# A change to a kernel

A Trainium2 kernel in Tile. Each change is traced through the code before it is run; then its result is given, and at the end why.

## The inputs

From the reference program:

~~~python
D_MODEL = 1024
BATCH = 1
SEQ = 512
DEPTH = 1
MEM_LEN = 256
HG_HEADS = 4
HG_KEY_DIM = 128
HG_VAL_DIM = 128
HG_CHUNK = 64
HG_QK = HG_HEADS * HG_KEY_DIM
HG_V = HG_HEADS * HG_VAL_DIM
SB_HEADS = 8
SB_HEAD_DIM = 64
SB_W = SB_HEADS * SB_HEAD_DIM
SB_BLOCK = 128
XA_HEADS = 4
XA_HEAD_DIM = D_MODEL // XA_HEADS
XA_W = XA_HEADS * XA_HEAD_DIM
N_GROUPS = 4
EXPERTS_PER_GROUP = 4
N_EXPERTS = N_GROUPS * EXPERTS_PER_GROUP
TOP_K_INNER = 2
EXPERT_FF = 512
IN_SPLITS = (HG_QK, HG_QK, HG_V, HG_V, SB_W, SB_W, SB_W, D_MODEL, D_MODEL)
N_IN = HG_QK * 2 + HG_V * 2 + SB_W * 3 + D_MODEL * 2
LN_EPS = 1e-5
RMS_EPS = 1e-6
DN_ALPHA = (2 * DEPTH) ** 0.25
DN_BETA = (8 * DEPTH) ** -0.25
kernel_name = "hybrid_hgrn2_stickbreaking_hmoe_deepnorm"
_drawn_inputs = setup_inputs
def setup_inputs(seed: int = 0) -> dict:
    key = jax.random.key(seed)
    ks = jax.random.split(key, 32)
    f32 = jnp.float32
    def nrm(k, shape, scale):
        return jax.random.normal(k, shape, f32) * scale
    def gain(k, shape):
        return jnp.ones(shape, f32) + 0.02 * jax.random.normal(k, shape, f32)
    return {
        "x": nrm(ks[0], (BATCH, SEQ, D_MODEL), 1.0),
        "mem": nrm(ks[1], (BATCH, MEM_LEN, D_MODEL), 1.0),
        "ln_in_g": gain(ks[2], (D_MODEL,)),
        "ln_in_b": nrm(ks[3], (D_MODEL,), 0.02),
        "w_in": nrm(ks[4], (DEPTH, D_MODEL, N_IN), D_MODEL ** -0.5),
        "hg_lb_logits": nrm(ks[5], (DEPTH + 1, HG_QK), 0.1),
        "hg_norm_g": gain(ks[6], (DEPTH, HG_VAL_DIM)),
        "w_branch_a": nrm(ks[7], (DEPTH, HG_V, D_MODEL), HG_V ** -0.5 * DN_BETA),
        "w_branch_b": nrm(ks[8], (DEPTH, SB_W, D_MODEL), SB_W ** -0.5 * DN_BETA),
        "w_mix_out": nrm(ks[9], (DEPTH, D_MODEL, D_MODEL), D_MODEL ** -0.5 * DN_BETA),
        "ln1_g": gain(ks[10], (DEPTH, D_MODEL)),
        "ln1_b": nrm(ks[11], (DEPTH, D_MODEL), 0.02),
        "xa_wq": nrm(ks[12], (DEPTH, D_MODEL, XA_W), D_MODEL ** -0.5),
        "xa_wk": nrm(ks[13], (DEPTH, D_MODEL, XA_W), D_MODEL ** -0.5),
        "xa_wv": nrm(ks[14], (DEPTH, D_MODEL, XA_W), D_MODEL ** -0.5 * DN_BETA),
        "xa_wo": nrm(ks[15], (DEPTH, XA_W, D_MODEL), XA_W ** -0.5 * DN_BETA),
        "ln2_g": gain(ks[16], (DEPTH, D_MODEL)),
        "ln2_b": nrm(ks[17], (DEPTH, D_MODEL), 0.02),
        "router_wg": nrm(ks[18], (DEPTH, D_MODEL, N_GROUPS), D_MODEL ** -0.5),
        "router_bg": nrm(ks[19], (DEPTH, N_GROUPS), 0.01),
        "router_we": nrm(ks[20], (DEPTH, D_MODEL, N_EXPERTS), D_MODEL ** -0.5),
        "router_be": nrm(ks[21], (DEPTH, N_EXPERTS), 0.01),
        "moe_w1": nrm(ks[22], (DEPTH, N_EXPERTS, D_MODEL, EXPERT_FF), D_MODEL ** -0.5),
        "moe_w3": nrm(ks[23], (DEPTH, N_EXPERTS, D_MODEL, EXPERT_FF), D_MODEL ** -0.5),
        "moe_w2": nrm(ks[24], (DEPTH, N_EXPERTS, EXPERT_FF, D_MODEL), EXPERT_FF ** -0.5 * DN_BETA),
        "ln3_g": gain(ks[25], (DEPTH, D_MODEL)),
        "ln3_b": nrm(ks[26], (DEPTH, D_MODEL), 0.02),
    }
def setup_inputs(seed=0):
    import zlib
    import numpy as np
    out = dict(_drawn_inputs(seed))
    spreads = {}
    factors = {'hg_lb_logits': 4.735,
     'hg_norm_g': 27.669,
     'router_bg': 22.019,
     'router_be': 34.094,
     'ln3_g': 21.811,
     'ln3_b': 21.869}
    for name, (base, spread) in spreads.items():
        noise = np.random.default_rng([zlib.crc32(name.encode()), seed]).standard_normal(out[name].shape)
        drawn = base * np.exp(spread * noise) if base else spread * noise
        out[name] = __import__('jax').numpy.asarray(drawn.astype(out[name].dtype))
    for name, factor in factors.items():
        out[name] = (out[name] * factor).astype(out[name].dtype)
    return out
~~~

## The kernel

This version passes the check below. Parts that the changes do not touch are left out, as marked.

~~~python
from contextlib import ExitStack
import concourse.bass as bass
import concourse.tile as tile
from concourse import mybir
from concourse._compat import with_exitstack
F32 = mybir.dt.float32
F32R = mybir.dt.float32r
BF = mybir.dt.bfloat16
I8 = mybir.dt.int8
I32 = mybir.dt.int32
AF = mybir.ActivationFunctionType
ALU = mybir.AluOpType
AX = mybir.AxisListType
P = 128
T = 512
NT = 4
# ... lines 17 to 56 stand in the diff
                router_wg, router_bg, router_we, router_be, moe_w1, moe_w3, moe_w2, ln3_g, ln3_b, out,
                dbg=None, stop=None):
    nc = tc.nc
    ctx.enter_context(tc.manual_schedule())
    pp = ctx.enter_context(tc.tile_pool(name="pp", bufs=1))
    ps = ctx.enter_context(tc.tile_pool(name="ps", bufs=4, space=bass.MemoryType.PSUM))
    def tap(name, ap):
        if dbg and name in dbg:
            nc.sync.dma_start(dbg[name], ap)
# ... lines 66 to 72 stand in the diff
    q_i, q_f, q_q, q_g, q_qs, q_ks, q_vs = (block(w_in, c, 8) for c in (1024, 512, 0, 1536, 2048, 2560, 3072))
    q_ga = [block(w_in, c, 8) for c in (3584, 4096)]
    q_ba = [block(w_branch_a, c, 4) for c in (0, 512)]
    q_gb = [block(w_in, c, 8) for c in (4608, 5120)]
    q_bb = [block(w_branch_b, c, 4) for c in (0, 512)]
    q_mix, q_k = ([block(w, c, 8) for c in (0, 512)] for w in (w_mix_out, xa_wk))
    q_v = [block(xa_wv, 0, 8)]
    q_xq = [block(xa_wq, c, 8) for c in (0, 512)]
    q_v.append(block(xa_wv, 512, 8))
    q_wo = [block(xa_wo, c, 8) for c in (0, 512)]
    q_w1, q_w3, q_w2 = {}, {}, {}
    for e in range(17):
        if e < 16:
            q_w1[e], q_w3[e] = block(moe_w1[0, e], 0, 8), block(moe_w3[0, e], 0, 8)
        if e > 0:
            q_w2[e - 1] = [W.add(moe_w2[0, e - 1, k * P:(k + 1) * P].rearrange("(k p) n -> p k n", p=P))
                           for k in range(4)]
    def acc():
        return ps.tile([P, 512], F32, tag="acc", name=nc.get_next_instruction_name() + "_acc")
    def msp():
        return ps.tile([P, 512], F32, tag="ms", name=nc.get_next_instruction_name() + "_ms")
    def slot(i, shape, dt=F32, name=None):
        return pp.tile(shape, dt, tag=f"slot{i}", name=name)
    def work(name, shape, dt=F32, bufs=2):
        return pp.tile(shape, dt, tag=name, bufs=bufs, name=nc.get_next_instruction_name() + name)
    xres = pp.tile([P, NT, D], F32, name="xres")
    nc.sync.dma_start(xres[:, 0], x[0:P])
    gb_row = slot(4, [1, 2, D], name="gb_row")
    nc.scalar.dma_start(gb_row[:, 0], ln_in_g.unsqueeze(0))
    nc.scalar.dma_start(gb_row[:, 1], ln_in_b.unsqueeze(0))
    nc.scalar.dma_start(xres[:, 1], x[P:2 * P])
    ones = pp.tile([1, P], F32, name="ones")
    nc.vector.memset(ones, 1.0)
    gb_in = pp.tile([P, 2, D], F32, tag="gb", name="gb_in")
    for i in range(4):
        a = ps.tile([P, 512], F32, tag="acc", name=f"gbacc{i}")
        nc.tensor.matmul(a, ones, gb_row.rearrange("p a d -> p (a d)")[:, i * 512:(i + 1) * 512], start=True, stop=True)
        nc.scalar.copy(gb_in[:, i // 2, (i % 2) * 512:(i % 2 + 1) * 512], a)
    def row_bcast(ap, n):
        return bass.AP(tensor=ap.tensor, offset=ap.offset, ap=[[0, P], [1, n]])
    def load_gb(g, b):
        t = pp.tile([P, 2, D], F32, tag="gb", name=nc.get_next_instruction_name() + "gb")
# ... lines 115 to 122 stand in the diff
    nc.gpsimd.memset(ident, 1.0)
    nc.gpsimd.affine_select(ident, ident, pattern=[[-1, P]], compare_op=ALU.is_equal, fill=0.0, base=0,
                            channel_multiplier=1)
    mhalf = pp.tile([P, 16], F32, name="mhalf")
    nc.gpsimd.memset(mhalf, -0.5)
    lbl = pp.tile([P, 2, 4], F32, name="lbl")
    for r in range(2):
        nc.gpsimd.dma_start(lbl[:, r], hg_lb_logits[r].rearrange("(h p) -> p h", p=P))
    normg = pp.tile([P, P], F32, name="normg")
    nc.gpsimd.dma_start(normg, row_bcast(hg_norm_g, P))
    masks = pp.tile([P, 7, 64], I8, name="masks")
    nc.gpsimd.memset(masks, 1)
    for lv in range(7):
# ... lines 136 to 138 left out
        nc.gpsimd.affine_select(mk, mk, pattern=[[-2 * m, nb], [0, m]], compare_op=ALU.is_ge, fill=0.0, base=0,
                                channel_multiplier=1)
        nc.gpsimd.affine_select(mk, mk, pattern=[[2 * m, nb], [0, m]], compare_op=ALU.is_gt, fill=0.0, base=m,
                                channel_multiplier=-1)
    def mm3(o, lh, ll, rh, rl, start, stop):
        nc.tensor.matmul(o, lh, rh, start=start, stop=False)
        nc.tensor.matmul(o, lh, rl, start=False, stop=False)
        nc.tensor.matmul(o, ll, rh, start=False, stop=stop)
    def split(hi, lo, src):
        nc.scalar.copy(hi, src)
        nc.vector.tensor_tensor(lo, src, hi.bitcast(F32), op=ALU.subtract)
    side = []
    def tick(n=1.0):
        for s in list(side):
            s[1] -= n
            while s[1] <= 0:
                try:
                    s[1] += next(s[0]) or 1
# ... lines 157 to 164 stand in the diff
    def rsqrt(o, v):
        nc.gpsimd.tensor_tensor(o, v, mhalf[:, :v.shape[-1]], op=ALU.pow)
    def layer_norm(xt, gb):
        st = work("bnst", [P, 2, 6])
        for i in range(2):
            nc.vector.bn_stats(st[:, i], xt[:, i * 512:(i + 1) * 512])
        mv = work("bnmv", [P, 4])
        nc.vector.bn_aggr(mv[:, 0:2], st.rearrange("p a b -> p (a b)"))
        nc.vector.tensor_scalar(mv[:, 2:3], mv[:, 1:2], 1e-5, None, op0=ALU.add)
        rsqrt(mv[:, 3:4], mv[:, 2:3])
        nc.vector.scalar_tensor_tensor(xt, xt, mv[:, 0:1], gb[:, 0], op0=ALU.subtract, op1=ALU.mult)
        nc.vector.scalar_tensor_tensor(xt, xt, mv[:, 3:4], gb[:, 1], op0=ALU.mult, op1=ALU.add)
    def transposed(xt, hi, lo, t, nk=8):
        for q in range(nk // 4):
            p = msp()
            for i in range(4):
# ... lines 181 to 212 stand in the diff
            wh, wl = W.get(j)
            for m, a in enumerate(accs):
                for kk in range(2):
                    k = 2 * qi + kk
                    mm3(a[:, :n], wh[:, kk, m * P:(m + 1) * P], wl[:, kk, m * P:(m + 1) * P], xh(k), xl(k), k == 0,
                        k == 2 * len(qs) - 1)
# ... lines 219 to 224 stand in the diff
        return lambda k, t: ts[k // 4][:, k % 4, t * P:(t + 1) * P]
    def rows(ts):
        return lambda k: ts[k // 4][:, k % 4]
    V = slot(4, [P, NT, 512], name="hgV")
    def start_tile(t):
        transposed(xres[:, t], hTh, hTl, t)
# ... lines 231 to 237 stand in the diff
    lbm = pp.tile([P, 4], F32, name="lbm")
    nc.vector.tensor_tensor(lbm, lbl[:, 0], lbl[:, 1], op=ALU.max)
    nc.vector.tensor_tensor(lbl, lbl, lbm[:, None, :].to_broadcast([P, 2, 4]), op=ALU.subtract)
    nc.scalar.activation(lbl, lbl, AF.Exp)
    nc.vector.tensor_tensor(lbm, lbl[:, 0], lbl[:, 1], op=ALU.add)
    nc.vector.reciprocal(lbm, lbm)
    nc.vector.tensor_tensor(lb[:, 0:4], lbl[:, 0], lbm, op=ALU.mult)
    nc.vector.tensor_scalar(lb[:, 4:8], lb[:, 0:4], -1.0, 1.0, op0=ALU.mult, op1=ALU.add)
    FF = slot(5, [P, 4, T], name="hgF")
    K = slot(7, [P, 4, T], name="hgK")
    Q = slot(8, [P, 4, T], name="hgQ")
    ST = slot(9, [P, 4, 4, P], name="hgST")
    def ev_f(h, a):
        sg = work("w2k", [P, T], bufs=7)
        nc.scalar.activation(sg, a, AF.Sigmoid)
        nc.vector.tensor_scalar(FF[:, h], sg, lb[:, 4 + h:5 + h], lb[:, h:h + 1], op0=ALU.mult, op1=ALU.add)
        nc.vector.tensor_scalar(K[:, h], FF[:, h], -1.0, 1.0, op0=ALU.mult, op1=ALU.add)
    trans(q_f, rows(hTh), rows(hTl), ev_f)
    trans(q_q, rows(hTh), rows(hTl), lambda h, a: nc.scalar.copy(Q[:, h], a))
    tap("F", FF)
# ... lines 258 to 370 left out
    def stick():
        items = [(pr, e, b) for pr in range(4) for e in range(2) for b in range(4)]
        AT, wts, o = {}, {}, {}
        def weights(pr, e, b):
            es = slice(64 * e, 64 * e + 64)
# ... lines 376 to 384 left out
            nc.gpsimd.affine_select(kp[:, d], kp[:, d], pattern=[[-1, P]], compare_op=ALU.is_gt, fill=1.0,
                                    base=0, channel_multiplier=1)
            nc.gpsimd.affine_select(be[:, d], be[:, d], pattern=[[-1, P]], compare_op=ALU.is_gt, fill=0.0,
                                    base=0, channel_multiplier=1)
# ... lines 389 to 402 left out
        def values(pr, e):
            h = 2 * pr + e
            es = slice(64 * e, 64 * e + 64)
# ... lines 406 to 424 left out
    for cb in range(2):
# ... lines 426 to 428 left out
    for cb in range(2):
# ... lines 430 to 433 left out
    mTh = [slot(i, [P, 4, T], F32R, name=f"mTh{i}") for i in (4, 11)]
    mTl = [slot(i, [P, 4, T], F32R, name=f"mTl{i}") for i in (7, 12)]
    memt = slot(0, [P, 2, D], name="memt")
    nc.gpsimd.dma_start(memt, mem.rearrange("(t p) d -> p t d", p=P))
    for cb in range(2):
        def ev_b(m, a):
            g = gt[cb][:, m]
            nc.vector.tensor_tensor(g, g, a, op=ALU.mult)
            nc.vector.tensor_tensor(g, g, Y[cb][:, m], op=ALU.add)
            split(mTh[cb][:, m], mTl[cb][:, m], g)
        trans(q_bb[cb], lambda k: oTb_h[:, k], lambda k: oTb_l[:, k], ev_b)
    tap("m", mTh[0].bitcast(F32))
    gb1 = load_gb(ln1_g, ln1_b)
    def residual(cb):
        def ev(t, a):
            s = xres[:, t, cb * 512:(cb + 1) * 512]
            nc.vector.scalar_tensor_tensor(s, s, ALPHA, a, op0=ALU.mult, op1=ALU.add)
        return ev
    meTh = slot(9, [P, 8, 256], F32R, name="meTh")
    meTl = slot(10, [P, 8, 256], F32R, name="meTl")
    def mem_side():
        yield 4
        for t in range(2):
            transposed(memt[:, t], [meTh[:, 0:4], meTh[:, 4:8]], [meTl[:, 0:4], meTl[:, 4:8]], t)
            yield 2
# ... lines 459 to 468 stand in the diff
    VXh = slot(13, [P, 2, D], F32R, name="VXh")
    VXl = slot(8, [P, 2, D], F32R, name="VXl")
    x1h = [slot(i, [P, 4, T], F32R, name=f"x1h{i}") for i in (0, 1)]
    x1l = [slot(i, [P, 4, T], F32R, name=f"x1l{i}") for i in (2, 3)]
    def x1_side():
        yield 8
        for t in range(NT):
            transposed(xres[:, t], x1h, x1l, t)
            yield 4
    begin(x1_side())
    for cb in range(2):
        trans(q_k[cb], lambda k: meTh[:, k], lambda k: meTl[:, k],
              lambda m, a: split(KXh[:, 4 * cb + m], KXl[:, 4 * cb + m], a), n=256)
    def project_v(cb):
        cs = slice(cb * 512, (cb + 1) * 512)
        natural(q_v[cb], lambda k, t: meTh[:, k, t * P:(t + 1) * P], lambda k, t: meTl[:, k, t * P:(t + 1) * P],
                lambda t, a: split(VXh[:, t, cs], VXl[:, t, cs], a), tiles=range(2))
    project_v(0)
    finish()
    gb2 = load_gb(ln2_g, ln2_b)
# ... lines 489 to 497 left out
    def scores(h):
        pt = [msp(), msp()]
        for tp in range(2):
# ... lines 501 to 506 left out
            mx = work("xamx", [P, 8], bufs=4)
# ... lines 508 to 510 left out
            for u in range(2):
                us = slice(u * 256, (u + 1) * 256)
                nc.scalar.activation(ex[:, us], s[:, us], AF.Exp, bias=mx[:, 2 + u:3 + u], scale=1.0 / 16,
                                     accum_out=mx[:, 4 + u:5 + u])
# ... lines 515 to 525 left out
        for mc in range(2):
            hi = work("w2k", [P, T], F32R, bufs=7)
            lo = work("w2k", [P, T], F32R, bufs=7)
            split(hi, lo, pt[mc])
            PT[h].append((hi, lo))
        yield 2
    def attend(h):
        oX[h] = slot((4, 7, 11, 12)[h], [P, 2, 2, T], F32R, name=f"oX{h}")
        for vc in range(2):
            o = msp()
            c0 = h * 256 + vc * P
            for mc in range(2):
                mm3(o, VXh[:, mc, c0:c0 + P], VXl[:, mc, c0:c0 + P], *PT[h][mc], mc == 0, mc == 1)
            split(oX[h][:, 0, vc], oX[h][:, 1, vc], o)
            yield 1
    def cross(heads):
        for h in heads:
            yield from scores(h)
            yield from attend(h)
    project_q(0)
    begin(cross((0, 1)))
    project_q(1)
    finish()
    def cross2():
# ... lines 550 to 565 stand in the diff
        n = 1
        for d in shape:
            n *= d
        w = n if dt != BF else n // 2
        t = m13[:, used[0]:used[0] + w]
        used[0] += w
        t = t if dt == F32 else t.bitcast(dt)
        names = "abc"[:len(shape)]
        if len(shape) == 1:
            return t
        return t.rearrange(f"p ({' '.join(names)}) -> p {' '.join(names)}", **{n: d for n, d in zip(names, shape)})
    wr = take([8, 20], F32)
    nc.gpsimd.dma_start(wr[:, :, 0:4], router_wg[0].rearrange("(k p) n -> p k n", p=P))
    nc.gpsimd.dma_start(wr[:, :, 4:20], router_we[0].rearrange("(k p) n -> p k n", p=P))
    rbias = take([20], F32)
    nc.gpsimd.dma_start(rbias[:, 0:4], row_bcast(router_bg, 4))
    nc.gpsimd.dma_start(rbias[:, 4:20], row_bcast(router_be, 16))
# ... lines 583 to 589 stand in the diff
    nc.gpsimd.memset(ones_b, 1.0)
    tri_b = take([P], BF)
    nc.gpsimd.memset(tri_b, 1.0)
    nc.gpsimd.affine_select(tri_b, tri_b, pattern=[[1, P]], compare_op=ALU.is_gt, fill=0.0, base=0,
                            channel_multiplier=-1)
    cols_b = take([NT, 16, 8], BF)
    nc.gpsimd.iota(cols_b[:, :, :, 0], pattern=[[0, NT], [0, 16]], base=0, channel_multiplier=1,
# ... lines 597 to 605 stand in the diff
    NE = 16
    M12 = take([NT, 2, NE], F32)
    Mb = take([NT, NE], BF)
    pm = take([NT, NE], F32)
    rt = {}
    def route_in(t):
        nc.gpsimd.dma_start(x2d[t * P:(t + 1) * P], xres[:, t])
        for q in range(2):
            p = msp()
# ... lines 615 to 715 stand in the diff
    def turn_in(e):
        t = xgT[e % 2]
        for q in range(2):
            p = msp()
# ... lines 720 to 738 stand in the diff
        a = up(e, q_w1[e])
        sl = work("w2k", [P, T], bufs=7)
        nc.scalar.activation(sl, a, AF.Silu)
        b = up(e, q_w3[e])
        nc.vector.tensor_tensor(sl, sl, b, op=ALU.mult)
        return sl
    def turn_hidden(e, h):
        p = msp()
        for i in range(4):
            nc.tensor.transpose(p[:, i * P:(i + 1) * P], h[:, i * P:(i + 1) * P], ident)
        hT[e] = (work("w2k", [P, T], F32R, bufs=7), work("w2k", [P, T], F32R, bufs=7))
        split(*hT[e], p)
    def down(e):
        a = [acc(), acc()]
        hh, hl = hT.pop(e)
        for k, j in enumerate(q_w2[e]):
            wh, wl = W.get(j)
            for n in range(2):
# ... lines 757 to 769 stand in the diff
    blk = take([4, NE, 3])
    ev, bv, fl, cum = (blk[:, i] for i in range(4))
    nc.gpsimd.iota(ev, pattern=[[1, NE], [0, 3]], base=0, channel_multiplier=0, allow_small_or_imprecise_dtypes=True)
    nc.gpsimd.iota(bv, pattern=[[0, NE], [P, 3]], base=P, channel_multiplier=0, allow_small_or_imprecise_dtypes=True)
    nth = take([8])
    nc.gpsimd.iota(nth, pattern=[[1, 8]], base=1, channel_multiplier=0, allow_small_or_imprecise_dtypes=True)
    listed = take([2, 8])
    more = take([10], I32)
    def list_blocks():
        p = msp()
        for t in range(NT):
            nc.tensor.matmul(p[:, 0:NE], ones_b, Mb[:, t], start=t == 0, stop=t == NT - 1)
        cnt = work("rtL", [P, NE])
        nc.vector.tensor_copy(cnt, p[:, 0:NE])
        nc.vector.tensor_tensor(fl, cnt[:, :, None].to_broadcast([P, NE, 3]), bv, op=ALU.is_gt)
        f1, c1 = fl.rearrange("p a b -> p (a b)"), cum.rearrange("p a b -> p (a b)")
        nc.vector.tensor_tensor_scan(c1, f1, f1, 0.0, ALU.add, ALU.bypass)
        nc.vector.tensor_copy(more[:, 8:9], c1[:, 47:48])
        w = work("w2k", [P, 8, 48], bufs=7)
        hit = work("w2k", [P, 8, 48], bufs=7)
        nc.vector.tensor_tensor(hit, c1[:, None, :].to_broadcast([P, 8, 48]),
                                nth[:, :, None].to_broadcast([P, 8, 48]), op=ALU.is_equal)
        nc.vector.tensor_tensor(hit, hit, f1[:, None, :].to_broadcast([P, 8, 48]), op=ALU.mult)
        for i, v in enumerate((ev, bv)):
            nc.vector.tensor_tensor(w, hit, v.rearrange("p a b -> p (a b)")[:, None, :].to_broadcast([P, 8, 48]),
                                    op=ALU.mult)
            nc.vector.tensor_reduce(listed[:, i], w, op=ALU.add, axis=AX.X)
# ... lines 797 to 801 left out
    def one_block():
        nc.vector.tensor_copy(more[:, 0:1], listed[:, 0, 0:1])
        e = nc.sync.value_load(more[0:1, 0:1], min_val=0, max_val=NE - 1)
        eq = pp.tile([P, NE], F32, name="ob_eq", tag="rtL", bufs=2)
        nc.vector.tensor_scalar(eq, iota16, listed[:, 0, 0:1], None, op0=ALU.is_equal)
        s12 = slot(12, [P, 2, D], name="ob12")
        xo, xoT = s12[:, 0], s12[:, 1]
        t3 = work("w2k", [P, NT, 8, NE], bufs=7)
# ... lines 810 to 816 stand in the diff
                                eq[:, None, None, :].to_broadcast([P, NT, 8, NE]), op=ALU.mult)
        nc.vector.tensor_reduce(po[:, 16:48].rearrange("p (t c) -> p t c", c=8), t3, op=ALU.add, axis=AX.X)
        cb = work("oh2", [P, NT, 8], BF, bufs=1)
        nc.vector.tensor_copy(cb, po[:, 16:48].rearrange("p (t c) -> p t c", c=8))
        oh = work("sbk", [P, NT, P], BF)
# ... lines 822 to 831 stand in the diff
                                     bounds_check=T - 1, oob_is_err=False)
        for q in range(2):
            p = msp()
            for i in range(4):
                nc.tensor.transpose(p[:, i * P:(i + 1) * P], xo[:, (4 * q + i) * P:(4 * q + i + 1) * P], ident)
# ... lines 837 to 843 stand in the diff
            nc.sync.dma_start(w.rearrange("p (k n) -> p k n", n=src.shape[-1]), src)
            return w
        def dyn(w, r0, r1):
            return w[0, bass.ds(e, 1), r0:r1].rearrange("e (k p) n -> p (e k) n", p=P)
        hs = []
# ... lines 849 to 855 stand in the diff
                                     stop=k == 7)
            hs.append(a)
        h = work("w2k", [P, T], bufs=7)
        nc.scalar.activation(h, hs[0], AF.Silu)
        nc.vector.tensor_tensor(h, h, hs[1], op=ALU.mult)
        p = msp()
        for i in range(4):
            nc.tensor.transpose(p[:, i * P:(i + 1) * P], h[:, i * P:(i + 1) * P], ident)
        ht = work("w2k", [P, T], bufs=7)
# ... lines 865 to 877 stand in the diff
    for e in range(NE):
        if e == 2:
            list_blocks()
# ... lines 881 to 883 left out
        if e + 1 < NE:
# ... lines 885 to 888 left out
        if e + 2 < NE:
            gather(e + 2)
    down(NE - 1)
    gb3 = load_gb(ln3_g, ln3_b)
    for t in range(NT):
        y = slot((0, 1, 2, 3)[t], [P, 2, D], name=f"yt{t}")
        nc.sync.dma_start(y, yd.rearrange("(r n) d -> n r d", r=2)[t * P:(t + 1) * P])
        nc.vector.scalar_tensor_tensor(xres[:, t], xres[:, t], ALPHA, y[:, 0], op0=ALU.mult, op1=ALU.add)
        nc.vector.tensor_tensor(xres[:, t], xres[:, t], y[:, 1], op=ALU.add)
        layer_norm(xres[:, t], gb3)
        nc.scalar.dma_start(out[t * P:(t + 1) * P], xres[:, t])
# ... lines 900 to 903 left out
def kernel(**inputs):
# ... lines 905 to 911 left out
    for name in _INS:
        a = _np.ascontiguousarray(inputs[name])
        arrays[f"in_{name}_dram"] = a
        args.append(nc.dram_tensor(f"in_{name}_dram", a.shape, _mybir.dt.from_np(a.dtype), kind="ExternalInput").ap())
    for i, (shape, dtype) in enumerate(_OUTS):
        dt = _mybir.dt.from_np(_np.dtype(dtype))
        args.append(nc.dram_tensor(f"out_{i}_dram", shape, dt, kind="ExternalOutput").ap())
# ... lines 919 to 923 left out
~~~

## The check

Each version is built for the chip and then run in the instruction-level simulator with its race detector on. The run must end, and the outputs must be finite and agree with the reference within bounds. A version can fail by a data race, a semaphore race, a deadlock, NaN or inf, wrong values, a read of memory that it has not written, or a refusal by the build. The simulator fills memory that was never written with NaN and refuses most reads of bytes that still belong to an earlier tile. Tile gives a tile its slot at its first write; tiles of one tag take their slots in the order in which the code first writes them, while other ready work may be reordered; a deadlock over slots is found when the kernel is built.

## Change 1, to the kernel above

~~~diff
--- before.py
+++ after.py
@@ -17,40 +17,48 @@
 D = 1024
 ALPHA = 2.0 ** 0.25
 class Weights:
-    def __init__(self, nc, pool, ahead):
-        self.nc, self.pool, self.ahead = nc, pool, ahead
-        self.src, self.free, self.raw, self.parts = [], [], {}, {}
+    def __init__(self, nc, ahead):
+        self.nc, self.ahead = nc, ahead
+        self.src, self.raw_free, self.raw, self.parts = [], [], {}, {}
+        self.out_free, self.placed, self.own = [], {}, {}
         self.loaded = self.split = 0
     def add(self, ap):
         self.src.append(ap)
         return len(self.src) - 1
-    def buffers(self, bufs):
-        self.free += bufs
+    def buffers(self, raw=(), out=()):
+        self.raw_free += raw
+        self.out_free += out
         self.load()
     def load(self):
-        while self.free and self.loaded < len(self.src):
-            ap, buf = self.src[self.loaded], self.free.pop(0)
-            t = buf() if callable(buf) else buf
-            n = ap.shape[-1]
-            self.nc.sync.dma_start(t.rearrange("p (k n) -> p k n", n=n), ap)
-            self.raw[self.loaded] = (t, buf)
+        while self.raw_free and self.loaded < len(self.src):
+            ap, buf = self.src[self.loaded], self.raw_free.pop(0)
+            self.nc.sync.dma_start(buf.rearrange("p (k n) -> p k n", n=ap.shape[-1]), ap)
+            self.raw[self.loaded] = buf
             self.loaded += 1
     def prepare(self, upto):
         while self.split <= min(upto, len(self.src) - 1):
             j = self.split
-            raw, buf = self.raw.pop(j)
-            hi = self.pool.tile([P, 1024], F32R, tag="whi", bufs=4, name=f"whi{j}")
-            lo = self.pool.tile([P, 1024], F32R, tag="wlo", bufs=4, name=f"wlo{j}")
+            if j in self.placed:
+                hi, lo = self.placed[j]
+            elif self.out_free:
+                hi, lo = self.own[j] = self.out_free.pop(0)
+            else:
+                return
+            raw = self.raw.pop(j)
             self.nc.scalar.copy(hi, raw)
             self.nc.vector.tensor_tensor(lo, raw, hi.bitcast(F32), op=ALU.subtract)
             n = self.src[j].shape[-1]
             self.parts[j] = tuple(a.rearrange("p (k n) -> p k n", n=n) for a in (hi, lo))
             self.split += 1
-            self.free.append(buf)
+            self.raw_free.append(raw)
             self.load()
-    def get(self, j, last=None):
-        self.prepare(j + self.ahead if last is None else min(j + self.ahead, last))
+    def get(self, j):
+        self.prepare(j + self.ahead)
         return self.parts[j]
+    def done(self, j):
+        del self.parts[j]
+        if j in self.own:
+            self.out_free.append(self.own.pop(j))
 @with_exitstack
 def tile_kernel(ctx, tc, x, mem, ln_in_g, ln_in_b, w_in, hg_lb_logits, hg_norm_g, w_branch_a, w_branch_b,
                 w_mix_out, ln1_g, ln1_b, xa_wq, xa_wk, xa_wv, xa_wo, ln2_g, ln2_b,
@@ -66,7 +74,7 @@
     x, mem, out = x[0], mem[0], out[0]
     w_in, w_branch_a, w_branch_b, w_mix_out = w_in[0], w_branch_a[0], w_branch_b[0], w_mix_out[0]
     xa_wq, xa_wk, xa_wv, xa_wo = xa_wq[0], xa_wk[0], xa_wv[0], xa_wo[0]
-    W = Weights(nc, pp, 2)
+    W = Weights(nc, 2)
     def block(w, c0, nk):
         return [W.add(w[2 * q * P:(2 * q + 2) * P, c0:c0 + 512].rearrange("(k p) n -> p k n", p=P))
                 for q in range(nk // 2)]
@@ -115,8 +123,9 @@
         nc.gpsimd.dma_start(t[:, 0], row_bcast(g, D))
         nc.gpsimd.dma_start(t[:, 1], row_bcast(b, D))
         return t
-    W.buffers([(lambda i=i: pp.tile([P, 1024], F32, tag=f"raw{i}", name=nc.get_next_instruction_name() + "raw"))
-               for i in range(4)])
+    raws = pp.tile([P, 4, 1024], F32, name="raws")
+    outs = pp.tile([P, 4, 2, 1024], F32R, name="outs")
+    W.buffers([raws[:, i] for i in range(4)], [(outs[:, i, 0], outs[:, i, 1]) for i in range(4)])
     for t in (2, 3):
         nc.scalar.dma_start(xres[:, t], x[t * P:(t + 1) * P])
     ident = pp.tile([P, P], F32, name="ident")
@@ -157,8 +166,8 @@
                 except StopIteration:
                     side.remove(s)
                     break
-    def begin(gen):
-        side.append([gen, 0])
+    def begin(gen, wait=0):
+        side.append([gen, wait])
     def finish(gen=None):
         while side:
             tick()
@@ -181,32 +190,33 @@
                 nc.tensor.transpose(p[:, i * P:(i + 1) * P], xt[:, (4 * q + i) * P:(4 * q + i + 1) * P], ident)
             pv = p.rearrange("p (k n) -> p k n", n=P)
             split(hi[q][:, :, t * P:(t + 1) * P], lo[q][:, :, t * P:(t + 1) * P], pv)
-    def natural(qs, xh, xl, evac, tiles=range(NT), major=False, before=None):
-        if major:
-            for t in tiles:
-                if before:
-                    before(t)
-                a = acc()
-                for qi, j in enumerate(qs):
-                    wh, wl = W.get(j, None if t == tiles[-1] else qs[-1])
-                    for kk in range(2):
-                        k = 2 * qi + kk
-                        mm3(a, xh(k, t), xl(k, t), wh[:, kk], wl[:, kk], k == 0, k == 2 * len(qs) - 1)
-                    if j != qs[-1]:
-                        tick()
-                evac(t, a)
-                tick()
-            return
+    def piece(a, qi, qn, w, xh, xl, nk=2):
+        for kk in range(nk):
+            k = nk * qi + kk
+            mm3(a, xh(k), xl(k), w[0][:, kk], w[1][:, kk], k == 0, k == nk * qn - 1)
+    def natural(qs, xh, xl, evac, tiles=range(NT)):
         accs = [acc() for t in tiles]
         for qi, j in enumerate(qs):
-            wh, wl = W.get(j)
+            w = W.get(j)
             for t, a in zip(tiles, accs):
-                for kk in range(2):
-                    k = 2 * qi + kk
-                    mm3(a, xh(k, t), xl(k, t), wh[:, kk], wl[:, kk], k == 0, k == 2 * len(qs) - 1)
+                piece(a, qi, len(qs), w, lambda k: xh(k, t), lambda k: xl(k, t))
                 if j == qs[-1]:
                     evac(t, a)
                 tick()
+            W.done(j)
+    def natural_major(qss, xh, xl, evac, before=None):
+        for t in range(NT):
+            if before:
+                before(t)
+            for c, qs in enumerate(qss):
+                a = acc()
+                for qi, j in enumerate(qs):
+                    piece(a, qi, len(qs), W.get(j), lambda k: xh(k, t), lambda k: xl(k, t))
+                    if t == NT - 1:
+                        W.done(j)
+                    if j == qs[-1]:
+                        evac(c, t, a)
+                    tick()
     def trans(qs, xh, xl, evac, n=T):
         accs = [acc() for m in range(4)]
         for qi, j in enumerate(qs):
@@ -219,6 +229,7 @@
                 if j == qs[-1]:
                     evac(m, a[:, :n])
                 tick()
+            W.done(j)
     hTh = [slot(i, [P, 4, T], F32R, name=f"hTh{i}") for i in (0, 1)]
     hTl = [slot(i + 2, [P, 4, T], F32R, name=f"hTl{i}") for i in (0, 1)]
     def cols(ts):
@@ -231,7 +242,7 @@
         if t + 1 < NT:
             layer_norm(xres[:, t + 1], gb_in)
     layer_norm(xres[:, 0], gb_in)
-    natural(q_i, cols(hTh), cols(hTl), lambda t, a: nc.scalar.copy(V[:, t], a), major=True, before=start_tile)
+    natural_major([q_i], cols(hTh), cols(hTl), lambda c, t, a: nc.scalar.copy(V[:, t], a), before=start_tile)
     tap("h", xres)
     tap("V", V)
     lb = pp.tile([P, 8], F32, name="lb")
@@ -459,10 +470,10 @@
     begin(mem_side())
     natural(q_mix[0], cols(mTh), cols(mTl), residual(0))
     finish()
-    def ev_mix1(t, a):
+    def ev_mix1(c, t, a):
         residual(1)(t, a)
         layer_norm(xres[:, t], gb1)
-    natural(q_mix[1], cols(mTh), cols(mTl), ev_mix1, major=True)
+    natural_major([q_mix[1]], cols(mTh), cols(mTl), ev_mix1)
     tap("x1", xres)
     KXh = slot(5, [P, 8, 256], F32R, name="KXh")
     KXl = slot(6, [P, 8, 256], F32R, name="KXl")
@@ -550,16 +561,17 @@
         yield from scores(2)
         yield from scores(3)
     begin(cross2())
+    for i, j in enumerate(q_wo[0]):
+        w = slot(i, [P, 2, 1024], F32R, name=f"wo{i}")
+        W.placed[j] = (w[:, 0], w[:, 1])
     project_v(1)
     begin(attend(2))
     finish()
     begin(attend(3))
     finish()
     tap("oX", oX[0].bitcast(F32))
-    ring = [slot(i, [P, 2, D], name=f"ring{i}") for i in (0, 1, 2, 3, 5, 6, 9, 10)]
     def oc(part):
         return lambda k, t: oX[k // 2][:, part, k % 2, t * P:(t + 1) * P]
-    natural(q_wo[0], oc(0), oc(1), residual(0))
     m13 = slot(13, [P, 2 * D], name="m13")
     used = [0]
     def take(shape, dt=F32):
@@ -583,7 +595,7 @@
     w4 = take([4], F32)
     nc.gpsimd.iota(w4, pattern=[[-1, 4]], base=4, channel_multiplier=0, allow_small_or_imprecise_dtypes=True)
     off_row = take([1], F32)
-    nc.gpsimd.iota(off_row, pattern=[[0, 1]], base=4096, channel_multiplier=1, allow_small_or_imprecise_dtypes=True)
+    nc.gpsimd.iota(off_row, pattern=[[0, 1]], base=0, channel_multiplier=1, allow_small_or_imprecise_dtypes=True)
     slots_b = take([P], BF)
     nc.gpsimd.iota(slots_b, pattern=[[1, P]], base=0, channel_multiplier=0, allow_small_or_imprecise_dtypes=True)
     ones_b = take([P], BF)
@@ -597,9 +609,9 @@
                    allow_small_or_imprecise_dtypes=True)
     nc.gpsimd.iota(cols_b[:, :, :, 1], pattern=[[P, NT], [0, 16]], base=0, channel_multiplier=0,
                    allow_small_or_imprecise_dtypes=True)
-    nc.gpsimd.memset(cols_b[:, :, :, 2], 1.0)
+    nc.gpsimd.memset(cols_b[:, :, :, 2], -4096.0)
     nc.gpsimd.memset(cols_b[:, :, :, 7], 0.0)
-    W.buffers([s[:, i] for s in ring for i in range(2)])
+    W.buffers([s[:, i] for s in [slot(i, [P, 2, D], name=f"ring{i}") for i in (5, 6, 9, 10)] for i in range(2)])
     x2T = slot(12, [P, 2, 8, P], name="x2T")
     x2d = tc.dram_tile([T, D], F32, name="x2d")
     yd = tc.dram_tile([2 * T, D], F32, name="yd")
@@ -615,101 +627,134 @@
             for i in range(4):
                 nc.tensor.transpose(p[:, i * P:(i + 1) * P], xres[:, t, (4 * q + i) * P:(4 * q + i + 1) * P], ident)
             nc.scalar.copy(x2T[:, t % 2, 4 * q:4 * q + 4].rearrange("p k n -> p (k n)"), p)
+    rtp = {}
     def route_scores(t):
-        p = msp()
+        p = rtp[t] = msp()
         for k in range(8):
             nc.tensor.matmul(p[:, 0:20], x2T[:, t % 2, k], wr[:, k], start=k == 0, stop=k == 7)
-        rt[t] = L = work("rtL", [P, 20])
-        nc.vector.tensor_tensor(L, p[:, 0:20], rbias, op=ALU.add)
     def first_max(oh, v, mx, tmp, m2):
+        n = v.shape[1]
         nc.vector.tensor_reduce(mx, v, op=ALU.max, axis=AX.X)
-        nc.vector.scalar_tensor_tensor(tmp, v, mx, w4, op0=ALU.is_equal, op1=ALU.mult)
+        nc.vector.tensor_tensor(tmp, v, mx[:, :, None].to_broadcast([P, n, 4]), op=ALU.is_equal)
+        nc.vector.tensor_tensor(tmp, tmp, w4[:, None, :].to_broadcast([P, n, 4]), op=ALU.mult)
         nc.vector.tensor_reduce(m2, tmp, op=ALU.max, axis=AX.X)
-        nc.vector.tensor_scalar(oh, tmp, m2, None, op0=ALU.is_equal)
-    def softmax4(o, v, s):
-        nc.vector.tensor_reduce(s[:, 0:1], v, op=ALU.max, axis=AX.X)
-        nc.vector.tensor_scalar(s[:, 1:2], s[:, 0:1], -1.0, None, op0=ALU.mult)
-        nc.scalar.activation(o, v, AF.Exp, bias=s[:, 1:2], accum_out=s[:, 2:3])
-        nc.vector.reciprocal(s[:, 3:4], s[:, 2:3])
-        nc.vector.tensor_scalar(o, o, s[:, 3:4], None, op0=ALU.mult)
+        nc.vector.tensor_tensor(oh, tmp, m2[:, :, None].to_broadcast([P, n, 4]), op=ALU.is_equal)
     def route_choose(t):
-        L = rt[t]
-        s = work("rts", [P, 64])
-        pg, gh, es, pe, o1, o2, tmp = (s[:, 16 + 4 * i:20 + 4 * i] for i in range(7))
-        softmax4(pg, L[:, 0:4], s[:, 0:4])
-        first_max(gh, pg, s[:, 4:5], tmp, s[:, 5:6])
-        sel = work("rtsel", [P, 4, 4])
-        nc.vector.tensor_tensor(sel, L[:, 4:20].rearrange("p (j k) -> p k j", k=4),
-                                gh[:, None, :].to_broadcast([P, 4, 4]), op=ALU.mult)
-        nc.vector.tensor_reduce(es, sel, op=ALU.add, axis=AX.X)
-        softmax4(pe, es, s[:, 8:12])
-        first_max(o1, pe, s[:, 6:7], tmp, s[:, 5:6])
-        nc.vector.scalar_tensor_tensor(pe, o1, -2.0, pe, op0=ALU.mult, op1=ALU.add)
-        first_max(o2, pe, s[:, 7:8], tmp, s[:, 5:6])
-        for r, o in ((0, o1), (1, o2)):
-            nc.vector.tensor_tensor(M12[:, t, r].rearrange("p (j k) -> p j k", k=4),
-                                    gh[:, :, None].to_broadcast([P, 4, 4]), o[:, None, :].to_broadcast([P, 4, 4]),
-                                    op=ALU.mult)
+        s = rt[t] = work("rts", [P, 9, 20])
+        L, tmp, oh, oh2 = (s[:, i].rearrange("p (j k) -> p j k", k=4) for i in (0, 1, 2, 3))
+        mx, m2 = s[:, 4, 0:5], s[:, 4, 8:13]
+        nc.vector.tensor_tensor(s[:, 0], rtp[t][:, 0:20], rbias, op=ALU.add)
+        nc.vector.tensor_reduce(mx, L, op=ALU.max, axis=AX.X)
+        nc.vector.tensor_tensor(L, L, mx[:, :, None].to_broadcast([P, 5, 4]), op=ALU.subtract)
+        nc.scalar.activation(s[:, 0], s[:, 0], AF.Exp)
+        nc.vector.tensor_reduce(mx, L, op=ALU.add, axis=AX.X)
+        nc.vector.reciprocal(mx, mx)
+        nc.vector.tensor_tensor(L, L, mx[:, :, None].to_broadcast([P, 5, 4]), op=ALU.mult)
+        first_max(oh, L, s[:, 5, 0:5], tmp, m2)
+        nc.vector.scalar_tensor_tensor(s[:, 0], s[:, 2], -2.0, s[:, 0], op0=ALU.mult, op1=ALU.add)
+        first_max(oh2[:, 1:5], L[:, 1:5], s[:, 5, 6:10], tmp[:, 1:5], m2[:, 1:5])
+        gh = s[:, 2, 0:4, None].to_broadcast([P, 4, 4])
+        for r, o in ((0, oh), (1, oh2)):
+            nc.vector.tensor_tensor(M12[:, t, r].rearrange("p (j k) -> p j k", k=4), gh, o[:, 1:5], op=ALU.mult)
         nc.vector.tensor_tensor(Mb[:, t], M12[:, t, 0], M12[:, t, 1], op=ALU.add)
+    ohs = {}
+    def route_place(t):
         p = msp()
         for u in range(t):
             nc.tensor.matmul(p[:, 0:NE], ones_b, Mb[:, u], start=u == 0, stop=False)
         nc.tensor.matmul(p[:, 0:NE], tri_b, Mb[:, t], start=t == 0, stop=True)
         nc.vector.scalar_tensor_tensor(pm[:, t], p[:, 0:NE], 1.0, Mb[:, t], op0=ALU.add, op1=ALU.mult)
         nc.vector.tensor_scalar(pm[:, t], pm[:, t], -1.0, None, op0=ALU.add)
-        nc.vector.tensor_tensor(s[:, 12:13], s[:, 6:7], s[:, 7:8], op=ALU.add)
-        nc.vector.reciprocal(s[:, 13:14], s[:, 12:13])
-        nc.vector.tensor_scalar(s[:, 14:16], s[:, 6:8], s[:, 13:14], s[:, 4:5], op0=ALU.mult, op1=ALU.mult)
-        gm = work("rtg", [P, 2, NE])
-        nc.vector.tensor_scalar(gm[:, 0], M12[:, t, 0], s[:, 14:15], None, op0=ALU.mult)
-        nc.vector.scalar_tensor_tensor(gm[:, 0], M12[:, t, 1], s[:, 15:16], gm[:, 0], op0=ALU.mult, op1=ALU.add)
+        for e in range(2):
+            if t == 0:
+                ohs[e] = work("sbk", [P, NT, P], BF)
+            one_hot(e, t)
+    def one_hot(e, t):
+        nc.vector.tensor_scalar(ohs[e][:, t], slots_b, pm[:, t, e:e + 1], None, op0=ALU.is_equal)
+    def route_gates(t):
+        s = rt[t]
+        nc.vector.tensor_tensor(s[:, 6, 0:4], s[:, 5, 1:5], s[:, 5, 6:10], op=ALU.add)
+        nc.vector.reciprocal(s[:, 6, 0:4], s[:, 6, 0:4])
+        nc.vector.tensor_tensor(s[:, 6, 4:8], s[:, 5, 1:5], s[:, 6, 0:4], op=ALU.mult)
+        nc.vector.tensor_tensor(s[:, 6, 8:12], s[:, 5, 6:10], s[:, 6, 0:4], op=ALU.mult)
+        nc.vector.tensor_scalar(s[:, 6, 4:12], s[:, 6, 4:12], s[:, 5, 0:1], None, op0=ALU.mult)
+        g = [s[:, 7, 0:NE], s[:, 8, 0:NE]]
+        for r in range(2):
+            nc.vector.tensor_tensor(g[r].rearrange("p (j k) -> p j k", k=4),
+                                    M12[:, t, r].rearrange("p (j k) -> p j k", k=4),
+                                    s[:, 6, 4 + 4 * r:8 + 4 * r, None].to_broadcast([P, 4, 4]), op=ALU.mult)
+        nc.vector.tensor_tensor(g[0], g[0], g[1], op=ALU.add)
         nc.vector.tensor_copy(cols_b[:, t, :, 3], M12[:, t, 1])
         for i in range(3):
-            nc.vector.tensor_copy(cols_b[:, t, :, 4 + i], gm[:, i % 2])
+            nc.vector.tensor_copy(cols_b[:, t, :, 4 + i], g[i % 2])
             if i < 2:
-                nc.vector.tensor_tensor(gm[:, (i + 1) % 2], gm[:, i % 2], cols_b[:, t, :, 4 + i], op=ALU.subtract)
+                nc.vector.tensor_tensor(g[(i + 1) % 2], g[i % 2], cols_b[:, t, :, 4 + i], op=ALU.subtract)
     gidx = take([NE], I32)
     sidx = take([NE], I32)
     gate = take([NE], F32)
-    def slots_of(info, g, s, w):
-        n = info.shape[1]
-        f = work("slf", [P, 4, NE])
-        nc.vector.tensor_copy(f[:, 3, :n], info[:, :, 1])
-        nc.vector.tensor_tensor(f[:, 0, :n], f[:, 3, :n], info[:, :, 0], op=ALU.add)
-        nc.vector.tensor_scalar(f[:, 1, :n], info[:, :, 2], -1.0, 1.0, op0=ALU.mult, op1=ALU.add)
-        nc.vector.scalar_tensor_tensor(f[:, 0, :n], f[:, 1, :n], off_row, f[:, 0, :n], op0=ALU.mult, op1=ALU.add)
-        nc.vector.tensor_copy(g, f[:, 0, :n])
-        nc.vector.scalar_tensor_tensor(s, info[:, :, 3], float(T), f[:, 0, :n], op0=ALU.mult, op1=ALU.add)
-        nc.vector.tensor_copy(f[:, 2, :n], info[:, :, 4])
-        nc.vector.tensor_tensor(f[:, 2, :n], f[:, 2, :n], info[:, :, 5], op=ALU.add)
-        nc.vector.tensor_tensor(w, f[:, 2, :n], info[:, :, 6], op=ALU.add)
-    def dispatch(es):
+    slf = take([3, NE])
+    def rows_of(info, g, red):
+        nc.vector.tensor_reduce(red, info[:, :, 0:3], op=ALU.add, axis=AX.X)
+        nc.vector.tensor_scalar(g, red, 4096.0, None, op0=ALU.add)
+    def outs_of(info, s, w, red, f):
+        nc.vector.scalar_tensor_tensor(f, info[:, :, 3], float(T), red, op0=ALU.mult, op1=ALU.add)
+        nc.vector.tensor_scalar(red, red, 0.0, off_row, op0=ALU.is_equal, op1=ALU.mult)
+        nc.vector.scalar_tensor_tensor(s, f, 4096.0, red, op0=ALU.add, op1=ALU.add)
+        nc.vector.tensor_reduce(w, info[:, :, 4:7], op=ALU.add, axis=AX.X)
+    def sums(p, oh, col, c0, c1):
+        for t in range(NT):
+            nc.tensor.matmul(p[:, c0:c1], oh[:, t], col(t)[:, c0:c1], start=t == 0, stop=t == NT - 1)
+    def dispatch(e):
+        oh = ohs[e] = work("sbk", [P, NT, P], BF)
+        for t in range(NT):
+            one_hot(e, t)
         p = msp()
-        for i, e in enumerate(es):
-            oh = work("sbk", [P, NT, P], BF)
-            for t in range(NT):
-                nc.vector.tensor_scalar(oh[:, t], slots_b, pm[:, t, e:e + 1], None, op0=ALU.is_equal)
-            for t in range(NT):
-                nc.tensor.matmul(p[:, 8 * i:8 * i + 7], oh[:, t], cols_b[:, t, e, 0:7], start=t == 0, stop=t == NT - 1)
-        sl = slice(es[0], es[-1] + 1)
-        slots_of(p[:, 0:8 * len(es)].rearrange("p (e c) -> p e c", c=8), gidx[:, sl], sidx[:, sl], gate[:, sl])
-    def ev_wo1(t, a):
-        residual(1)(t, a)
-        layer_norm(xres[:, t], gb2)
-    natural(q_wo[1], oc(0), oc(1), ev_wo1, major=True)
-    tap("x2", xres)
-    for t in range(NT):
-        route_in(t)
-        route_scores(t)
-        route_choose(t)
+        sums(p, oh, lambda t: cols_b[:, t, e], 0, 7)
+        info, es = p[:, 0:8].unsqueeze(1), slice(e, e + 1)
+        rows_of(info, gidx[:, es], slf[:, 0, es])
+        outs_of(info, sidx[:, es], gate[:, es], slf[:, 0, es], slf[:, 1, es])
     xg = slot(8, [P, 2, D], name="xg")
     nc.gpsimd.memset(xg.rearrange("p a d -> p (a d)"), 0.0)
-    xgT = [slot(i, [P, 2, 8, P], F32R, name=f"xgT{i}") for i in (4, 7)]
-    ys = slot(11, [P, 2, D], name="ys")
     def gather(e):
         nc.gpsimd.indirect_dma_start(out=xg[:, e % 2], out_offset=None, in_=x2d[:, :],
                                      in_offset=bass.IndirectOffsetOnAxis(ap=gidx[:, e:e + 1], axis=0),
                                      bounds_check=T - 1, oob_is_err=False)
+    def route(t):
+        route_in(t)
+        yield 1
+        route_scores(t)
+        yield 1
+        route_choose(t)
+        yield 3
+        route_place(t)
+        route_gates(t)
+    def ev_wo(c, t, a):
+        residual(c)(t, a)
+        if c == 1:
+            layer_norm(xres[:, t], gb2)
+            if t < NT - 1:
+                begin(route(t), 6)
+    natural_major(q_wo, oc(0), oc(1), ev_wo)
+    tap("x2", xres)
+    finish()
+    W.buffers([s[:, i] for s in [slot(i, [P, 2, D], name=f"ring{i}") for i in (0, 1, 2, 3)] for i in range(2)])
+    t = NT - 1
+    route_in(t)
+    route_scores(t)
+    route_choose(t)
+    route_place(t)
+    early = [msp(), msp()]
+    for e in range(2):
+        sums(early[e], ohs[e], lambda t: cols_b[:, t, e], 0, 3)
+        rows_of(early[e][:, 0:8].unsqueeze(1), gidx[:, e:e + 1], slf[:, 0, e:e + 1])
+        gather(e)
+    route_gates(t)
+    for e in range(2):
+        sums(early[e], ohs[e], lambda t: cols_b[:, t, e], 3, 7)
+        es = slice(e, e + 1)
+        outs_of(early[e][:, 0:8].unsqueeze(1), sidx[:, es], gate[:, es], slf[:, 0, es], slf[:, 1, es])
+    xgT = [slot(i, [P, 2, 8, P], F32R, name=f"xgT{i}") for i in (4, 7)]
+    ys = slot(11, [P, 2, D], name="ys")
     def scatter(y, idx):
         nc.gpsimd.indirect_dma_start(out=yd[:, :], out_offset=bass.IndirectOffsetOnAxis(ap=idx, axis=0),
                                      in_=y, in_offset=None, bounds_check=2 * T - 1, oob_is_err=False)
@@ -720,19 +765,13 @@
             for i in range(4):
                 nc.tensor.transpose(p[:, i * P:(i + 1) * P], xg[:, e % 2, (4 * q + i) * P:(4 * q + i + 1) * P], ident)
             split(t[:, 0, 4 * q:4 * q + 4], t[:, 1, 4 * q:4 * q + 4], p.rearrange("p (k n) -> p k n", n=P))
-    dispatch([0])
-    gather(0)
-    dispatch([1])
-    gather(1)
     turn_in(0)
     hT = {}
     def up(e, qs):
         a = acc()
         for qi, j in enumerate(qs):
-            wh, wl = W.get(j)
-            for kk in range(2):
-                k = 2 * qi + kk
-                mm3(a, xgT[e % 2][:, 0, k], xgT[e % 2][:, 1, k], wh[:, kk], wl[:, kk], k == 0, k == 7)
+            piece(a, qi, 4, W.get(j), lambda k: xgT[e % 2][:, 0, k], lambda k: xgT[e % 2][:, 1, k])
+            W.done(j)
             tick()
         return a
     def hidden(e):
@@ -757,13 +796,14 @@
                 ns = slice(n * 512, (n + 1) * 512)
                 mm3(a[n], hh[:, k * P:(k + 1) * P], hl[:, k * P:(k + 1) * P], wh[:, 0, ns], wl[:, 0, ns], k == 0,
                     k == 3)
+            W.done(j)
             tick()
         for n in range(2):
             nc.scalar.activation(ys[:, e % 2, n * 512:(n + 1) * 512], a[n], AF.Copy, scale=gate[:, e:e + 1])
         scatter(ys[:, e % 2], sidx[:, e:e + 1])
     def dispatch_side():
         for e in range(2, NE):
-            dispatch([e])
+            dispatch(e)
             yield 2
     iota16 = take([NE])
     nc.gpsimd.iota(iota16, pattern=[[1, NE]], base=0, channel_multiplier=0, allow_small_or_imprecise_dtypes=True)
@@ -810,7 +850,7 @@
         nc.vector.tensor_tensor(t3[:, :, 0], pm, eq[:, None, :].to_broadcast([P, NT, NE]), op=ALU.mult)
         nc.vector.tensor_tensor(t3[:, :, 1], Mb, eq[:, None, :].to_broadcast([P, NT, NE]), op=ALU.mult)
         nc.vector.tensor_tensor(t3[:, :, 0], t3[:, :, 0], t3[:, :, 1], op=ALU.add)
-        po = work("rts", [P, 64])
+        po = work("ob64", [P, 64], bufs=1)
         nc.vector.tensor_reduce(po[:, 0:4], t3[:, :, 0], op=ALU.add, axis=AX.X)
         nc.vector.tensor_scalar(po[:, 0:4], po[:, 0:4], -1.0, listed[:, 1, 0:1], op0=ALU.add, op1=ALU.subtract)
         nc.vector.tensor_tensor(t3, cols_b.rearrange("p t e c -> p t c e"),
@@ -822,10 +862,11 @@
         for t in range(NT):
             nc.vector.tensor_scalar(oh[:, t], slots_b, po[:, t:t + 1], None, op0=ALU.is_equal)
         p = msp()
-        for t in range(NT):
-            nc.tensor.matmul(p[:, 0:7], oh[:, t], cb[:, t, 0:7], start=t == 0, stop=t == NT - 1)
+        sums(p, oh, lambda t: cb[:, t], 0, 7)
         ix = work("obx", [P, 2], I32, bufs=1)
-        slots_of(p[:, 0:8].rearrange("p (e c) -> p e c", c=8), ix[:, 0:1], ix[:, 1:2], po[:, 4:5])
+        info = p[:, 0:8].unsqueeze(1)
+        rows_of(info, ix[:, 0:1], po[:, 8:9])
+        outs_of(info, ix[:, 1:2], po[:, 4:5], po[:, 8:9], po[:, 9:10])
         nc.gpsimd.memset(xo, 0.0)
         nc.gpsimd.indirect_dma_start(out=xo, out_offset=None, in_=x2d[:, :],
                                      in_offset=bass.IndirectOffsetOnAxis(ap=ix[:, 0:1], axis=0),
@@ -837,7 +878,7 @@
             nc.scalar.copy(xoT[:, q * 512:(q + 1) * 512], p)
         g2 = pp.tile([P, 2, D], F32, tag="gb", name="obw")
         n = 0
-        def piece(src):
+        def fetch(src):
             nonlocal n
             w = g2[:, n % 2]
             n += 1
@@ -849,7 +890,7 @@
         for w in (moe_w1, moe_w3):
             a = acc()
             for q in range(4):
-                b = piece(dyn(w, 2 * q * P, (2 * q + 2) * P))
+                b = fetch(dyn(w, 2 * q * P, (2 * q + 2) * P))
                 for kk in range(2):
                     k = 2 * q + kk
                     nc.tensor.matmul(a, xoT[:, k * P:(k + 1) * P], b[:, kk * 512:(kk + 1) * 512], start=k == 0,
@@ -865,13 +906,13 @@
         nc.scalar.copy(ht, p)
         a = [acc(), acc()]
         for k in range(4):
-            b = piece(dyn(moe_w2, k * P, (k + 1) * P))
+            b = fetch(dyn(moe_w2, k * P, (k + 1) * P))
             for j in range(2):
                 nc.tensor.matmul(a[j], ht[:, k * P:(k + 1) * P], b[:, j * 512:(j + 1) * 512], start=k == 0, stop=k == 3)
         for j in range(2):
             nc.scalar.activation(xo[:, j * 512:(j + 1) * 512], a[j], AF.Copy, scale=po[:, 4:5])
         scatter(xo, ix[:, 1:2])
-        nx = work("rts", [P, 64])
+        nx = work("ob64", [P, 64], bufs=1)
         nc.vector.tensor_copy(nx[:, 0:14].rearrange("p (a b) -> p a b", a=2), listed[:, :, 1:8])
         nc.vector.tensor_copy(listed[:, :, 0:7], nx[:, 0:14].rearrange("p (a b) -> p a b", a=2))
     begin(dispatch_side())
~~~

### Trace

**Step 1. Hunks in order.**
- `Weights`: loses its pool. It has raw buffers, output pairs in `out_free`, pieces fixed by `placed`, and a `done`.
- `raws` (16 KiB) and `outs` (32 KiB) replace tags raw0-3, whi and wlo, which had the same total.
- `begin` takes a wait.
- `piece`, `natural`, `natural_major` and `trans` call `done`.
- `natural_major` replaces `major=True` for q_i and q_mix[1].
- `wo{i}` tiles go in slots 0-3 for q_wo[0]; the ring is cut to slots 5, 6, 9, 10 at first, with 0-3 added later.
- `off_row` starts at 0 and cols_b column 2 becomes -4096.
- Routing: `rts` becomes [P,9,20], work is batched over five rows, and `slf` moves into m13.
- The output projection becomes `natural_major(q_wo, ...)` and starts `route(t)` as side work for t = 0, 1, 2.
- `early` splits dispatch of experts 0 and 1 into two column ranges.
- `up` and `down` call `done`; `one_block` uses `ob64`, `rows_of`, `outs_of` and `fetch`.

**Step 2. Can `get(j)` miss `parts[j]` because `prepare` returned early?**
There are four output pairs. In `natural` and `trans`, `get(j)` splits to j+2 and `done(j)` follows, so three are held.

For `natural_major([q_i])`, pieces 0-3 take all four. At t=0, qi=2, the target is piece 4, `out_free` is empty, and `return` is taken. At t=3, `done(0)` and `done(1)` come before `get(2)`, which then splits piece 4.

For q_wo, pieces of q_wo[0] are in `placed` and take no pair, so the four pieces of q_wo[1] fit. At t=3, c=1, pairs are freed before w1 pieces ask for them. The suspicion closes on `if j in self.placed`.

**Step 3. Are the `wo{i}` slots free?**
`placed` is filled before `project_v(1)`. At its third piece, `prepare` reaches q_wo[0][0]. Slots 0-3 last held x1h and x1l, the inputs of the q projection in lines partly left out; `project_q(1)` is already issued by then. The first write is `self.nc.scalar.copy(hi, raw)`, which waits only on earlier work. No cycle is visible here.

**Step 4. Index arithmetic.**
For a filled place, `red` is token - 4096, so `g` is the token. For an empty one `red` is 0 and `g` is 4096, which exceeds `T - 1` and is skipped. For the scatter, filled gives 512·r + token, and empty gives 4096 + partition. -4096 is a power of two, exact in bf16. The values agree with the old ones in effect.

**Step 5. Two groups in one bank, `early[e]`.**
The first `sums` writes columns 0:3, and `rows_of` reads them. The second writes 3:7 with `start` on its first matmul. The Trainium skill (PSUM page) states that `first_mm` clears bits, not data, over the bank. Columns 0:3 are finished, and `red` lives in `slf`, so nothing is lost.

**Step 6. Operand shapes.**
`p[:, 0:8].unsqueeze(1)` is [P,1,8], and reducing 0:3 gives [P,1] into `slf[:, 0, es]`. `first_max` on five rows of four reads `mx` of five, and on four rows reads `m2[:, 1:5]`. `s[:, 5, 0:5]` and `s[:, 5, 6:10]` do not overlap. The vector operations take at most one PSUM tensor. `m13` gains 48 words against 2048; the printed takes are near 1200.

**Step 7. What do the side routes touch while the projection still runs?**
`ev_wo` runs `begin(route(t), 6)` after c=1. For t=0 the tick right after the evacuation leaves 5; the four ticks of t=1, c=0 leave 1; the tick of t=1, c=1, qi=0 leaves 0. So `route_in(0)` is traced in the middle of t=1. It transposes x2 into `ms` banks and then runs `nc.scalar.copy(x2T[:, t % 2, ...], p)`, the first write of `x2T`.

`x2T = slot(12, [P, 2, 8, P], name="x2T")`. Who holds slot12 then? `oX[h] = slot((4, 7, 11, 12)[h], [P, 2, 2, T], ...)` puts `oX[3]` in slot12, and `pp` has `bufs=1`. The reader is `oX[k // 2][:, part, k % 2, t * P:(t + 1) * P]`, so k = 6 and 7 read `oX[3]` for each t and for both c. The last read is at t=3, c=1, qi=3.

So the first write of `x2T` needs slot12 released, and the release depends on every accessor of `oX[3]`, including matmuls written two token tiles later.

**Step 8. Does that close into a cycle?**
One tick later, at t=1, c=1, qi=1, `route_scores(0)` places `nc.tensor.matmul(p[:, 0:20], x2T[:, t % 2, k], ...)` on TensorE. It waits for the ScalarE copy; the copy waits for slot12; slot12 waits for the TensorE matmuls of t=1 (qi=3), t=2 and t=3, which stand behind `route_scores(0)` in program order. The kernel enters `tc.manual_schedule()`, so written order appears to be kept per engine. The Trainium skill states that matmuls start and complete in program order. With that order the copy, the scores matmul and the later projection matmuls wait on one another.

**Step 9. Could something break it?**
In the old code the loop calling `route_in` came after both q_wo projections, so all reads of `oX[3]` preceded the `x2T` write. The change moved the calls and left the `x2T` slot line as it was. `xgT` (4, 7) and `ys` (11), which share tags with the other oX tiles, stand after the projection, so only slot12 is caught.

A scheduler free to move the projection matmuls of t=1..3 ahead of `route_scores(0)` could escape, since those need only weights already split and free `acc` banks. `manual_schedule` argues against that freedom.

**Step 10. Remaining places.**
`rts` with two buffers: `route(t)` ends about 11 ticks after it begins, and a new one starts every 8, so at most two live. `sbk` holds `ohs[0]` and `ohs[1]` until `early` has used them, and `dispatch(2)` comes later. `ob64` with one buffer: `po` is last read by `scale=po[:, 4:5]`, before `nx` is written. None fails.

**Step 11. Weighing.**
The only fault found is the slot12 cycle between `x2T` and `oX[3]`. It is met when the kernel is built, before any value is computed. The forecast is a deadlock over slots, with the remaining doubt resting on how much reordering `manual_schedule` permits.

Verdict before the run: it deadlocks (chance of passing: 14 in 100).

### Result

The version deadlocked.

~~~text
DeadlockException: Deadlock detected!
Tile x2T_4547 (needed by I-4679, InstTensorCopy from kernel.py::629) is waiting for a slot of tag 'slot12' of pool 'pp' (bufs=1); all of that tag's slots are held by oX3_4499.
If the tiles on a line above must be live at the same time, raise bufs= for their tag or give some of them another tag.
  line 960, in kernel: with _tile.TileContext(nc) as tc:
~~~

## Trying a fix

Steps 7 and 8 found this fault. `x2T_4547` is the tile whose write, I-4679 at line 629, waits for slot12, held by `oX3_4499` with bufs=1. The repair needs an 8 KiB home free throughout the projection; slot8 qualifies once `xg` and its memset follow `route_scores(3)`.

~~~diff
--- before.py
+++ after.py
@@ -613,5 +613,5 @@
     nc.gpsimd.memset(cols_b[:, :, :, 7], 0.0)
     W.buffers([s[:, i] for s in [slot(i, [P, 2, D], name=f"ring{i}") for i in (5, 6, 9, 10)] for i in range(2)])
-    x2T = slot(12, [P, 2, 8, P], name="x2T")
+    x2T = slot(8, [P, 2, 8, P], name="x2T")
     x2d = tc.dram_tile([T, D], F32, name="x2d")
     yd = tc.dram_tile([2 * T, D], F32, name="yd")
@@ -714,6 +714,4 @@
         rows_of(info, gidx[:, es], slf[:, 0, es])
         outs_of(info, sidx[:, es], gate[:, es], slf[:, 0, es], slf[:, 1, es])
-    xg = slot(8, [P, 2, D], name="xg")
-    nc.gpsimd.memset(xg.rearrange("p a d -> p (a d)"), 0.0)
     def gather(e):
         nc.gpsimd.indirect_dma_start(out=xg[:, e % 2], out_offset=None, in_=x2d[:, :],
@@ -742,4 +740,6 @@
     route_in(t)
     route_scores(t)
+    xg = slot(8, [P, 2, D], name="xg")
+    nc.gpsimd.memset(xg.rearrange("p a d -> p (a d)"), 0.0)
     route_choose(t)
     route_place(t)
~~~

Slot8 last held `VXl`, whose final reads in `attend(3)` precede the projection, so the copy into `x2T` waits on nothing behind it. `xg` then waits only for the scores matmuls of t=3, already written, and its memset still precedes `gather(0)`. Both tiles take 2048 words, so the space total stays. The risks are an unprinted user of slot8 and a second fault in the routing or weight buffers that the deadlock hid; a pass is likelier than not. Chance of passing: 77 in 100.

The patched version passed the check.

The run confirms that the build gets past slot12 and that the values agree; nothing was run on a chip. The patch cures the fault for the check, and routing still starts inside the projection. Given up is the early memset of `xg`, which now waits for the last reads of `x2T`. That slot8 is free rests partly on left-out lines. A tag of its own for `x2T` would also break the cycle, but the 8 KiB more do not fit beside the pool's other tags.

## Why change 1 failed

A single-buffer tag gives its slot to the next tile only when every accessor of the earlier tile is done, including reads written later in the code. This is Tile's slot rule, and matmuls kept in written order by `tc.manual_schedule()` turn such a wait into a cycle. Before the change, `route_in` ran after both `natural(q_wo...)` calls, so sharing the tag was safe.

On a chip. The build stops while the instructions are being ordered, so no program exists and nothing reaches a chip.

The trace in hindsight. Steps 7 and 8 decided it: the tick count and the slot pair hold. That `x2T` waits for a slot that `oX[3]` holds comes from the message; the TensorE half of the cycle is read from the code.

Step 2 is false in "At t=3, c=1, pairs are freed before w1 pieces ask for them": `get` targets j + 2, so the first w1 piece is asked for already at t = 0, c = 1, qi = 2, when `out_free` is empty and `prepare` takes `return`. It is harmless, since the split happens at t = 3. Step 1 is false in saying that `piece` calls `done`: `piece` issues only matmuls, and its callers call `done`; nothing rested on it.

Step 3 rested partly on left-out lines, and step 9 on a guess about `manual_schedule`. The result settles that no reordering escaped the cycle. The patched version passed, so no second fault was hidden from the check.

To carry over. When a change starts work earlier, inside a loop that was formerly finished first, list the tiles that work writes first and check whether earlier tiles that hold all the slots of the same tag are still used by later trips of that loop. It is a deadlock where those later uses are queued behind work that waits for the slot.
